# A change to a kernel

A Trainium2 kernel in raw Bass. Each change is traced through the code before it is run; then its result is given, and at the end why.

## The inputs

From the reference program:

~~~python
D_MODEL = 1024
BATCH = 1
SEQ = 512
DEPTH = 2
MIX_WIDTH = D_MODEL
A_HEADS = 6
A_QK_DIM = 32
A_V_DIM = 2 * A_QK_DIM
A_WIDTH = A_HEADS * A_V_DIM
POOL_WINDOWS = (2, 4, 8, 16)
POOL_GROUP_DIM = 64
POOL_GROUPS = len(POOL_WINDOWS)
POOL_WIDTH = POOL_GROUPS * POOL_GROUP_DIM
C_HEADS = 6
C_KV_GROUPS = 2
C_HEADS_PER_GROUP = C_HEADS // C_KV_GROUPS
C_HEAD_DIM = 64
C_WIDTH = C_HEADS * C_HEAD_DIM
C_KV_WIDTH = C_KV_GROUPS * C_HEAD_DIM
CMP_BLOCK = 32
CMP_STRIDE = 16
SEL_BLOCK = 64
N_SEL = 16
WINDOW = 512
N_BRANCH = 3
FORCED_SCORE = 1.0e4
D_FF = 4 * D_MODEL
ROPE_THETA = 10000.0
LN_EPS = 1e-5
RMS_EPS = 1e-6
ALPHA = (2 * DEPTH) ** 0.25
BETA = (8 * DEPTH) ** -0.25
Q_BLOCK = 128
NSA_Q_BLOCK = 64
N_IN = sum(IN_SPLITS)
kernel_name = "hymba_diffattn_pool_nsa_deepnorm"
_drawn_inputs = setup_inputs
def setup_inputs(seed: int = 0) -> dict:
    key = jax.random.key(seed)
    ks = jax.random.split(key, 22)
    def nrm(k, shape, s):
        return jax.random.normal(k, shape, jnp.float32) * s
    return {
        'x': nrm(ks[0], (BATCH, SEQ, D_MODEL), 1.0),
        'w_in': nrm(ks[1], (DEPTH, D_MODEL, N_IN), D_MODEL ** -0.5),
        'lam_q1': nrm(ks[2], (DEPTH, A_QK_DIM), 0.1),
        'lam_k1': nrm(ks[3], (DEPTH, A_QK_DIM), 0.1),
        'lam_q2': nrm(ks[4], (DEPTH, A_QK_DIM), 0.1),
        'lam_k2': nrm(ks[5], (DEPTH, A_QK_DIM), 0.1),
        'subln_g': 1.0 + nrm(ks[6], (DEPTH, A_V_DIM), 0.02),
        'w_pool': nrm(ks[7], (DEPTH, POOL_GROUPS, POOL_GROUP_DIM, POOL_GROUP_DIM), POOL_GROUP_DIM ** -0.5),
        'pool_scale': 1.0 + nrm(ks[8], (DEPTH, POOL_WIDTH), 0.1),
        'cmp_pe_k': nrm(ks[9], (DEPTH, CMP_BLOCK, C_HEAD_DIM), 0.1),
        'cmp_pe_v': nrm(ks[10], (DEPTH, CMP_BLOCK, C_HEAD_DIM), 0.1),
        'w_cmp_k': nrm(ks[11], (DEPTH, CMP_BLOCK, C_HEAD_DIM, C_HEAD_DIM), (CMP_BLOCK * C_HEAD_DIM) ** -0.5),
        'w_cmp_v': nrm(ks[12], (DEPTH, CMP_BLOCK, C_HEAD_DIM, C_HEAD_DIM), (CMP_BLOCK * C_HEAD_DIM) ** -0.5),
        'w_out': nrm(ks[13], (DEPTH, MIX_WIDTH, D_MODEL), BETA * MIX_WIDTH ** -0.5),
        'ln1_g': 1.0 + nrm(ks[14], (DEPTH, D_MODEL), 0.02),
        'ln1_b': nrm(ks[15], (DEPTH, D_MODEL), 0.02),
        'w_up': nrm(ks[16], (DEPTH, D_MODEL, D_FF), D_MODEL ** -0.5),
        'w_down': nrm(ks[17], (DEPTH, D_FF, D_MODEL), BETA * D_FF ** -0.5),
        'ln2_g': 1.0 + nrm(ks[18], (DEPTH, D_MODEL), 0.02),
        'ln2_b': nrm(ks[19], (DEPTH, D_MODEL), 0.02),
    }
def setup_inputs(seed=0):
    import zlib
    import numpy as np
    out = dict(_drawn_inputs(seed))
    spreads = {}
    factors = {'lam_q1': 2.785,
     'lam_k1': 3.65,
     'lam_q2': 4.552,
     'subln_g': 8.0,
     'pool_scale': 2.735,
     'cmp_pe_k': 8.0,
     'cmp_pe_v': 3.469}
    for name, (base, spread) in spreads.items():
        noise = np.random.default_rng([zlib.crc32(name.encode()), seed]).standard_normal(out[name].shape)
        drawn = base * np.exp(spread * noise) if base else spread * noise
        out[name] = __import__('jax').numpy.asarray(drawn.astype(out[name].dtype))
    for name, factor in factors.items():
        out[name] = (out[name] * factor).astype(out[name].dtype)
    return out
~~~

## The kernel

This version passes the check below. Parts that the changes do not touch are left out, as marked.

~~~python
from contextlib import ExitStack
import numpy as np
from concourse import mybir
F32 = mybir.dt.float32
F32R = mybir.dt.float32r
BF16 = mybir.dt.bfloat16
ALU = mybir.AluOpType
ACT = mybir.ActivationFunctionType
AX = mybir.AxisListType
P = 128
SEQ, D, DEPTH = 512, 1024, 2
TT = SEQ // P
KT = D // P
A_HEADS, A_DQ, DV = 6, 32, 64
C_HEADS, HG = 6, 3
N_IN = 2578
GATES = 18
WINDOWS = (2, 4, 8, 16)
N_CMP = 31
ALPHA = (2 * DEPTH) ** 0.25
LN_EPS, RMS_EPS = 1e-5, 1e-6
A_SCALE, C_SCALE = A_DQ ** -0.5, 64 ** -0.5
NEG = -1.0e30
O_VA, O_U, O_QC, O_KCM, O_VCM, O_KSL, O_VSL, O_KWI, O_VWI, O_G = (
    768, 1152, 1408, 1792, 1920, 2048, 2176, 2304, 2432, 2560)
T_QA, T_KA, T_VCM, T_U, T_QC, T_KCM, T_KSL, T_KWI, T_END = 0, 384, 768, 896, 1152, 1536, 1664, 1792, 1920
V_A, V_SL, V_WI, V_END = 0, 384, 512, 640
PIECES = ((0, 768, True, T_QA), (O_VA, 384, False, V_A), (O_U, 256, "boxes", 0),
          (O_QC, 384, "by_half", T_QC),
          (O_KCM, 128, True, T_KCM), (O_VCM, 128, True, T_VCM), (O_KSL, 128, True, T_KSL),
          (O_VSL, 128, False, V_SL), (O_KWI, 128, True, T_KWI), (O_VWI, 128, False, V_WI), (O_G, GATES, None, 0))
Q_KA, Q_VCM, Q_U, Q_QC, Q_KCM, Q_KSL, Q_KWI = 3, 6, 7, 9, 12, 13, 14
TURN_EARLY = ((12, 4), (6, 5), (0, 6), (3, 7)), ((1, 0), (4, 1), (2, 2), (5, 3))
N_MLP = 16
PARAMS = 20
M_POOL, M_C, M_A = 0, 2, 5
MLP = (("up", 0), ("up", 1), ("up", 2), ("up", 3), ("down", 0), ("down", 1), ("up", 4), ("up", 5),
       ("down", 2), ("down", 3), ("up", 6), ("up", 7), ("down", 4), ("down", 5), ("down", 6), ("down", 7))
IN_COLS = (((0, 384),), ((384, 384),), ((O_KCM, 256),), ((O_QC, 384),), ((O_VA, 384),), ((O_KSL, 128), (O_KWI, 128), (O_G, GATES)),
           ((O_U, 256), (O_VSL, 128), (O_VWI, 128)))
IN_CHUNKS = len(IN_COLS)
LAST = IN_CHUNKS - 1
U_IN, U_LAST, U_OUT, U_MLP = 0, 4 * LAST, 4 * IN_CHUNKS, 4 * IN_CHUNKS + 8
UNITS = U_MLP + 4 * N_MLP
RING = 4
TURN_BANK = (4, 0)
PARTS = ((0, 1), (2,), (3,))
BOTH = 6
PAIR = 2 * len(PARTS)
TASKS_A = 3 * PAIR
TILES_C = (((2, 0), (0, 0)), ((2, 1), (0, 1)), ((1, 0), (1, 1)), ((3, 0),), ((3, 1),))
PAIR_C = len(TILES_C)
TASKS = TASKS_A + 3 * PAIR_C
LAST_BANK, P_BANK = 4, 5
LAST_AT = {0: (0, 1), 1: (2,), 2: (3,), 3: (4,), 4: (5,), 5: (6,), 6: (7,), 7: (8,), 8: (9,), 9: (10,), 10: (11,), 11: (12,),
           12: (13, 14), 13: (15,)}
LAST_COPIED = {2: 0, 6: 1, 10: 2, 14: 3}
V_BANK = (7, 4)
OUT_SPLIT = (20, 25, 26, 30)
OUT_LOW = (22, 26, 27, 32)
SIDE = {2: (("compress", 0, 5), ("turn", 9, 6)), 4: (("turn", 10, 5), ("turn", 11, 6)), 6: (("cmp_scores", 0, 5), ("cmp_scores", 1, 6)),
# ... lines 62 to 64 left out
SIDES = sum(len(v) for v in SIDE.values())
SIDE_FIRST = {t: sum(len(SIDE[v]) for v in SIDE if v < t) for t in SIDE}
SIDE_END = {t: SIDE_FIRST[t] + len(SIDE[t]) for t in SIDE}
K_ID, K_BLK = 0, 128
K_ROPE = 256
ROPE_W = 16 + 32 + 16 + 32 + 32 + 64 + 32 + 64
R_CAQ, R_SAQ, R_CAK, R_SAK, R_CCK, R_SCK, R_CCQ, R_SCQ = 0, 16, 48, 64, 96, 128, 192, 224
BAND = P + 16
K_BAND = K_ROPE + TT * ROPE_W
K_FIRST = K_BAND + 4 * BAND
K_CM = K_FIRST + 4 * P
K_CB = K_CM + TT
K_LAM = K_CB + TT * 32
K_HALF = K_LAM + 2 * DEPTH
K_END = K_HALF + 1
K_MASK = K_END
# ... lines 81 to 89 left out
    def table(dim):
        inv = np.float32(1.0) / np.float32(10000.0) ** (np.arange(0, dim, 2, dtype=np.float32) / np.float32(dim))
        ang = np.arange(SEQ, dtype=np.float32)[:, None] * inv[None, :].astype(np.float32)
        c, s = np.cos(ang)[t], np.sin(ang)[t]
        return c, np.concatenate([-s, s], -1)
# ... lines 95 to 113 left out
def task(t):
    if t < TASKS_A:
        tiles = [(i, t % 2) for i in PARTS[t // 2 % len(PARTS)]]
        pair = t // PAIR
    else:
        tiles = TILES_C[(t - TASKS_A) % PAIR_C]
        pair = (t - TASKS_A) // PAIR_C
    by_tile = sorted(tiles)
    return pair, [(by_tile.index((i, m)), i, m, P * (i + 1), P * sum(j + 1 for j, _ in tiles[:a])) for a, (i, m) in enumerate(tiles)]
def both_maps(t):
    tiles = task(t)[1]
    return len(tiles) == 2 and tiles[0][1] == tiles[1][1]
def task_width(t):
    return sum(n for _, _, _, n, _ in task(t)[1])
def turns(t):
    return t >= TASKS_A or t % 2 == 1
def turn_number(t):
    return t // 2 if t < TASKS_A else TASKS_A // 2 + t - TASKS_A
TURNS = turn_number(TASKS)
def pieces(u):
    if u < U_OUT:
        return len(IN_COLS[u // 4])
    return {U_OUT + 1: 2, U_OUT + 2: 3, U_OUT + 5: 2, U_OUT + 6: 3}.get(u, 1)
PER_LAYER = dict(
# ... lines 138 to 140 left out
    in_copied=IN_CHUNKS * TT, roped_a=TT, roped_m=TT, roped_c=TT, last_done=3, roped_k=TT, bank_done=3 * 3,
# ... lines 142 to 150 left out
CHUNKS = [("in", c) for c in range(IN_CHUNKS)] + [("out", 0), ("out", 1)] + list(MLP)
def build(nc, x, w_in, lam_q1, lam_k1, lam_q2, lam_k2, subln_g, w_pool, pool_scale, cmp_pe_k, cmp_pe_v,
          w_cmp_k, w_cmp_v, w_out, ln1_g, ln1_b, w_up, w_down, ln2_g, ln2_b, consts, out):
    ctx = ExitStack()
    with ctx:
        top = [16512]
        def at(name, offset, shape, dt=F32):
            return nc.alloc_sbuf_tensor_at(name, [P] + list(shape), dt, offset=offset)
        def room(nbytes):
            top[0] += nbytes
            return top[0] - nbytes
        def sb(name, shape, dt=F32):
            size = int(np.prod(shape)) * (2 if dt == BF16 else 4)
            return at(name, room((size + 31) // 32 * 32), shape, dt)
# ... lines 165 to 174 left out
        xt_hi, xt_lo = at("xt_hi", ra, [KT, SEQ], F32R), at("xt_lo", ra + 16384, [KT, SEQ], F32R)
# ... lines 176 to 217 left out
        ps = ctx.enter_context(nc.psum_tensor("ps", [P, 8, 512], F32))
        def probs_of(t):
            return probs_a[:, t % 3] if t < TASKS_A else probs[:, t % 2]
        def turned_of(t):
            return (pt_a if t < TASKS_A else p_t)[:, turn_number(t) % 2]
        def x_part(kt):
            return tmp[:, kt % 4 // 2, 256 * (kt % 2):256 * (kt % 2) + 256]
        def kept_of(col):
            if col < T_VCM:
                return proj_a, col
            return (proj_b, col - T_VCM) if col < T_KSL else (proj_k, col - T_KSL)
        def turned_source(q, tt):
            kept, col = kept_of(q * P)
            return kept[:, tt, col:col + P]
        def sem(name):
            return ctx.enter_context(nc.semaphore(name))
        def raw_landed(layer, u):
            before = layer * sum(pieces(v) for v in range(u % RING, UNITS, RING))
            return 16 * (before + sum(pieces(v) for v in range(u % RING, u + 1, RING)))
        def nth(name, layer, n):
            return layer * PER_LAYER[name] + n
# ... lines 239 to 252 left out
        s_unit_used = sem("unit_used")
# ... lines 254 to 263 left out
        s_in_copied = sem("in_copied")
        s_roped_a = sem("roped_a")
# ... lines 266 to 271 left out
        s_turned_act = sem("turned_act")
        s_turned_dve = sem("turned_dve")
# ... lines 274 to 309 left out
        def unit_width(u):
            kind, c = CHUNKS[u // 4]
            return sum(n for _, n in IN_COLS[c]) if kind == "in" else 512
        def unit_of(ring, u):
            return ring[:, u % RING].rearrange("p (k c) -> p k c", k=2)[:, :, 0:unit_width(u)]
# ... lines 315 to 329 left out
        def rotate(tensor_tensor, link, tt, parts):
            base = parts[0][0]
            flat = ktmp[:] if base >= T_KSL else tmp[:].rearrange("p a c -> p (a c)")
            kept, off = kept_of(base)
            off = base - off
            k = K_ROPE + ROPE_W * tt
            for col, heads, dim, _, sc in parts:
                w, half = heads * dim, dim // 2
                xv = kept[:, tt, col - off:col - off + w].rearrange("p (h a d) -> p h a d", a=2, d=half)
                tv = flat[:, col - base:col - base + w].rearrange("p (h a d) -> p h a d", a=2, d=half)
                for a in range(2):
                    s = kc[:, k + sc + a * half:k + sc + (a + 1) * half].unsqueeze(1).to_broadcast([P, heads, half])
                    last = tensor_tensor(tv[:, :, a, :], xv[:, :, 1 - a, :], s, ALU.mult)
            link(last)
            for col, heads, dim, cc, _ in parts:
                w, half = heads * dim, dim // 2
                c = kc[:, k + cc:k + cc + half].unsqueeze(1).to_broadcast([P, 2 * heads, half])
                xf = kept[:, tt, col - off:col - off + w].rearrange("p (h d) -> p h d", d=half)
                last = tensor_tensor(xf, xf, c, ALU.mult)
            link(last)
            total = sum(h * d for _, h, d, _, _ in parts)
            whole = kept[:, tt, base - off:base - off + total]
            return tensor_tensor(whole, whole, flat[:, 0:total], ALU.add)
        @block.sync
        def _(sp):
            sp.dma_start(xres[:, 0, 0:512], x[0, 0:P, 0:512]).then_inc(s_x_in[0], 16)
            def unit(layer, u):
# ... lines 357 to 374 left out
                else:
                    for hh in range(2):
                        r = 640 + 192 * hh
                        sp.dma_start(to[64 * hh:64 * hh + 64], w_out[layer, r:r + 128, cols].rearrange("(k p) c -> p k c", p=64)) \
                            .then_inc(s_raw[u % RING], 16)
            def parameters(layer, first, end):
                loads = []
                for n, a in enumerate((ln1_g, ln1_b, ln2_g, ln2_b)):
# ... lines 383 to 432 left out
        def _(pool):
            chain = [0]
            def link(ins):
                ins.then_inc(s_chain_pool, 1)
                chain[0] += 1
                pool.wait_ge(s_chain_pool, chain[0])
            def split(layer, a, b):
                for u in range(a, b):
                    g = layer * UNITS + u
                    pool.wait_ge(s_hi_ready, nth("hi_ready", layer, u + 1))
                    if g >= RING:
                        pool.wait_ge(s_unit_used, g - RING + 1)
                    nc.gpsimd.tensor_tensor(unit_of(w_lo, u), unit_of(raw, u), unit_of(w_hi, u).bitcast(F32),
                                            ALU.subtract).then_inc(s_lo_ready, 1)
            def rstd_of(layer, ln):
                for tt in range(TT):
                    pool.wait_ge(s_stats, nth("stats", layer, TT * ln + tt + 1))
                    nc.gpsimd.tensor_tensor(rstd[:, tt:tt + 1], mv[:, tt, 1:2], kc[:, K_HALF:K_HALF + 1], ALU.pow) \
                        .then_inc(s_rstd, 1)
# ... lines 452 to 468 left out
            for layer in range(DEPTH):
                split(layer, 4, U_LAST - 2)
                pool.wait_ge(s_const_in, 32)
                pool.wait_ge(s_turned_act, nth("turned_act", layer, 2))
                pool.wait_ge(s_par_ready, nth("par_ready", layer, 1))
                pool.wait_ge(s_value_weights, nth("value_weights", layer, 16))
                link(rows_to_compress(1))
                split(layer, U_LAST - 2, U_LAST)
                link(rows_to_compress(0))
                nc.gpsimd.memset(ktmp[:, 0:1], 0.0).then_inc(s_cmp_rows, 1)
                split(layer, U_LAST, U_OUT)
                def rope_k(tt):
                    pool.wait_ge(s_in_copied, nth("in_copied", layer, TT * (LAST - 1) + tt + 1))
                    rotate(nc.gpsimd.tensor_tensor, link, tt, ((T_KSL, 4, 64, R_CCK, R_SCK),)).then_inc(s_roped_k, 1)
                    pool.wait_ge(s_roped_k, nth("roped_k", layer, tt + 1))
                def over24(a):
                    return cst[:, a, :].rearrange("p (i s) -> p i s", i=TT).unsqueeze(3).to_broadcast([P, TT, 6, 32])
                pool.wait_ge(s_cmp_rows, nth("cmp_rows", layer, 1))
                for tt in range(TT):
                    rope_k(tt)
                pool.wait_ge(s_cmp_max, nth("cmp_max", layer, 1))
                nc.gpsimd.tensor_tensor(cmp_s, cmp_s, over24(0), ALU.subtract).then_inc(s_cmp_shifted, 1)
                pool.wait_ge(s_cmp_factor, nth("cmp_factor", layer, 1))
                nc.gpsimd.tensor_tensor(cmp_s, cmp_s, over24(3), ALU.mult).then_inc(s_cmp_probs, 1)
                split(layer, U_OUT + 4, U_MLP + 2)
# ... lines 494 to 499 left out
        def _(pe):
# ... lines 501 to 521 left out
            def gemm_halves(layer, ln, s, bank):
                up = CHUNKS[s][0] == "up"
                for half in range(2):
                    cols = slice(256 * half, 256 * half + 256)
                    banks = range(4) if up else (2 * half, 2 * half + 1)
                    steps = [(k, banks) for k in range(KT)]
                    if up and half == 0:
                        steps[0:2] = [(0, (0, 1, 2)), (1, (0, 1, 2)), (0, (3,)), (1, (3,))]
                    ready = 0
                    for k, some in steps:
                        u = 4 * s + k // 2
                        if k >= ready:
                            if half == 0 and k % 2 == 0:
                                pe.wait_ge(s_lo_ready, nth("lo_ready", layer, u + 1))
                                pe.wait_ge(s_hi_ready, nth("hi_ready", layer, u + 1))
                            pe.wait_ge(s_xt_ready, nth("xt_ready", layer, 2 * KT * ln + KT * half + k + 1))
                            ready = k + 1
                        for b in some:
                            if up and half == 0 and k == 0:
                                pe.wait_ge(s_out_added, nth("out_added", layer, b + 1))
                            if up:
                                last = products(s, k, b, bank, xt_hi, xt_lo, cols)
                            else:
                                last = products(s, k, b, bank, xt_hi, xt_lo)
                        if half and k % 2:
                            last.then_inc(s_unit_used, 1)
                        if half == 0 and k == 4:
                            turn_half(layer, ln, 1)
            def products(s, k, b, bank, a_hi, a_lo, cols=slice(0, SEQ)):
# ... lines 551 to 562 left out
                return mm(o, a_hi[:, k, c], wl, start=False, stop=end)
            def gemm(layer, s, bank, a_hi, a_lo, ready, units=range(4), by_bank=0, ahead=None, halfway=None, between=None):
                def unit_ready(q):
                    pe.wait_ge(s_lo_ready, nth("lo_ready", layer, 4 * s + q + 1))
                    pe.wait_ge(s_hi_ready, nth("hi_ready", layer, 4 * s + q + 1))
                for q in units:
                    if by_bank and q >= by_bank:
                        break
                    unit_ready(q)
                    for k in (2 * q, 2 * q + 1):
                        ready(k)
                        for b in range(4):
                            last = products(s, k, b, bank, a_hi, a_lo)
                    last.then_inc(s_unit_used, 1)
                    if q == 1 and halfway:
                        halfway()
                if by_bank:
                    for b in range(4):
                        for k in range(2 * by_bank, KT):
                            if b == 0:
                                if k % 2 == 0:
                                    unit_ready(k // 2)
                                ready(k)
                            last = products(s, k, b, bank, a_hi, a_lo)
                            if b == 3 and k % 2:
                                last.then_inc(s_unit_used, 1)
                            if b == 3 and k == 5 and ahead:
                                ahead()
                        if b < 3:
                            last.then_inc(s_bank_done, 1)
                        if b < 2 and between:
                            between(b)
# ... lines 595 to 608 left out
            def scores_of_both(layer, t):
                if t:
                    pe.wait_ge(s_exped, nth("exped", layer, t))
                pair, tiles = task(t)
                masks([ps[:, bank, :] for bank in range(4)], tiles)
                for _, i, _, n, at_ in tiles:
                    for m in range(2):
                        for hh in range(2):
                            r = 32 * (2 * hh + m)
                            last = mm(ps[:, 2 * m + hh, at_:at_ + n], qa[pair][r:r + 32, i * P:n], ka[r:r + 32, pair, 0:n],
                                      start=False, stop=True, skip_group_check=True)
                last.then_inc(s_scores, 2)
# ... lines 621 to 645 left out
            def turn_p(layer, t):
                pe.wait_ge(s_probs, nth("probs", layer, t + 1))
                pe.wait_ge(s_p_copied, nth("p_copied", layer, turn_number(t)))
                if t == 1:
                    pe.wait_ge(s_in_copied, nth("in_copied", layer, TT * LAST))
                if t < TASKS_A and t - 1 in SIDE:
                    pe.wait_ge(s_side_emptied, nth("side_emptied", layer, SIDE_END[t - 1]))
                for hh in range(2):
                    for j in range(task_width(t) // P):
                        last = nc.tensor.transpose(ps[:, P_BANK + hh, j * P:(j + 1) * P], probs_of(t)[:, hh, j * P:(j + 1) * P], ident)
                last.then_inc(s_p_turned, 1)
            def values(layer, t):
# ... lines 658 to 662 left out
                elif t == TASKS_A:
                    pe.wait_ge(s_in_copied, nth("in_copied", layer, TT * IN_CHUNKS))
                    pe.wait_ge(s_oa_squared, nth("oa_squared", layer, 3))
                elif t == TASKS_A + PAIR_C:
# ... lines 667 to 692 left out
            def side(layer, t):
                if SIDE_FIRST[t]:
                    pe.wait_ge(s_side_emptied, nth("side_emptied", layer, SIDE_FIRST[t]))
                for kind, c, bank in SIDE[t]:
                    side_step(layer, kind, c, bank)
            def side_step(layer, kind, c, bank):
# ... lines 699 to 737 left out
                else:
                    pe.wait_ge(s_cmp_probs, nth("cmp_probs", layer, 1))
                    pe.wait_ge(s_in_copied, nth("in_copied", layer, TT * IN_CHUNKS))
                    for i in range(2):
                        for m, rl in ((0, P), (1, 64)):
                            o = 256 * i + 128 * m
                            src = cmp_s[:, 2 * c + i, 4 * m:4 * m + rl // 32, :].rearrange("p s n -> p (s n)")
                            last = nc.tensor.transpose(ps[0:rl, bank, o:o + P], src, ident)
                last.then_inc(s_side_ready, 1)
            def turn_early(layer, n):
                pe.wait_ge(s_roped_a, nth("roped_a", layer, TT))
                if n == 0:
                    pe.wait_ge(s_roped_m, nth("roped_m", layer, TT))
                    pe.wait_ge(s_in_copied, nth("in_copied", layer, 4 * TT))
                else:
                    pe.wait_ge(s_in_copied, nth("in_copied", layer, 5 * TT))
                for q, bank in TURN_EARLY[n]:
                    for tt in range(TT):
                        last = nc.tensor.transpose(ps[:, bank, tt * P:(tt + 1) * P], turned_source(q, tt), ident)
                    last.then_inc(s_turned, 1)
            def last_chunk(layer, n):
                b, q = n // 4, n % 4
                if q == 0:
                    pe.wait_ge(s_in_copied, nth("in_copied", layer, TT * LAST + b if b else TT * (LAST - 1) + 1))
                for k in (2 * q, 2 * q + 1):
                    if b == 0 and k % 2 == 0:
                        pe.wait_ge(s_lo_ready, nth("lo_ready", layer, U_LAST + k // 2 + 1))
                        pe.wait_ge(s_hi_ready, nth("hi_ready", layer, U_LAST + k // 2 + 1))
                    last = products(LAST, k, b, LAST_BANK - b, xt_hi, xt_lo)
                    if b == 3 and k % 2:
                        last.then_inc(s_unit_used, 1)
                    elif k == KT - 1:
                        last.then_inc(s_last_done, 1)
            pe.wait_ge(s_ident_in, 16)
            for layer in range(DEPTH):
                if layer == 0:
                    turn_half(0, 0, 0)
                for k, s in enumerate(range(LAST)):
                    if k >= 2:
                        pe.wait_ge(s_in_copied, nth("in_copied", layer, TT * (k - 1)))
                    if k == 2:
                        pe.wait_ge(s_par_ready, nth("par_ready", layer, 1))
                    if k == LAST - 1:
                        pe.wait_ge(s_turned_act, nth("turned_act", layer, 2))
                        pe.wait_ge(s_turned_dve, nth("turned_dve", layer, 2))
                    def turn_parameters():
                        pe.wait_ge(s_params, nth("params", layer, PER_LAYER["params"]))
                        pe.wait_ge(s_xt_ready, nth("xt_ready", layer, 2 * KT))
                        pe.wait_ge(s_in_copied, nth("in_copied", layer, 1))
                        nc.tensor.transpose(ps[:, 0, 0:32], ln_raw[0:32, :], ident[0:32, 0:32])
                        for n in range(2):
                            last = nc.tensor.transpose(ps[:, 0, 32 + 32 * n:64 + 32 * n], pe_raw[0:32, n, :], ident[0:32, 0:32])
                        last.then_inc(s_par_turned, 1)
                    def first_scores(t):
                        if t == 0:
                            pe.wait_ge(s_masks, 1)
                            pe.wait_ge(s_turned_dve, nth("turned_dve", layer, 4))
                            pe.wait_ge(s_turned_act, nth("turned_act", layer, 4))
                            scores_of_both(layer, 0)
                    if k == 0:
                        gemm_halves(layer, 0, s, 0)
                    else:
                        gemm(layer, s, 4 * (k % 2), xt_hi, xt_lo, lambda kt: None, by_bank=2 if k == LAST - 1 else 0,
                             halfway=(lambda: turn_early(layer, k - 4)) if k >= 4 else turn_parameters if k == 1 else None,
                             between=first_scores if k == LAST - 1 else None)
                def mixed(k):
                    if k == M_POOL:
                        pe.wait_ge(s_pool_mixed, nth("pool_mixed", layer, 2))
                    elif k >= M_A:
                        pe.wait_ge(s_oa_mixed, nth("oa_mixed", layer, k - M_A + 1))
                    elif k >= M_C:
                        pe.wait_ge(s_oc_mixed, nth("oc_mixed", layer, k - M_C + 1))
                def first_of_out(layer, t):
                    pe.wait_ge(s_exped, nth("exped", layer, t + 1))
                    pe.wait_ge(s_lo_ready, nth("lo_ready", layer, U_OUT + 1))
                    pe.wait_ge(s_hi_ready, nth("hi_ready", layer, U_OUT + 1))
                    for k in range(2):
                        mixed(k)
                        for b in (2 * (t % 2), 2 * (t % 2) + 1):
                            last = products(IN_CHUNKS, k, b, 0, mt_hi, mt_lo)
                    if t == TASKS - 1:
                        last.then_inc(s_unit_used, 1)
                def second_of_out(layer, k):
                    pe.wait_ge(s_lo_ready, nth("lo_ready", layer, U_OUT + 2))
                    pe.wait_ge(s_hi_ready, nth("hi_ready", layer, U_OUT + 2))
                    mixed(k)
                    for b in range(4):
                        last = products(IN_CHUNKS, k, b, 0, mt_hi, mt_lo)
                    if k == 3:
                        last.then_inc(s_unit_used, 1)
                for t in range(TASKS):
                    if t < 2 * BOTH - 2 and t % 2:
# ... lines 830 to 851 left out
                for k in range(N_MLP):
# ... lines 853 to 859 left out
                    else:
                        g = c // 2
                        a = (he_hi, he_lo) if g % 2 == 0 else (mt_hi, mt_lo)
                        gemm(layer, IN_CHUNKS + 2 + k, 4 * ((k + 1) % 2), *a,
                             lambda kt: pe.wait_ge(s_hid_ready, nth("hid_ready", layer, 8 * g + kt + 1)), by_bank=0 if k < N_MLP - 1 else 2 if layer < DEPTH - 1 else 1,
                             ahead=(lambda: turn_half(layer + 1, 0, 0)) if layer < DEPTH - 1 else None)
        @block.scalar
        def _(act):
            A = nc.scalar.activation
            done = [0]
            def split_to(layer, end):
                for u in range(done[0], min(end, UNITS)):
                    g = layer * UNITS + u
                    act.wait_ge(s_raw[u % RING], raw_landed(layer, u))
                    if g >= RING:
                        act.wait_ge(s_unit_used, g - RING + 1)
                    A(unit_of(w_hi, u), unit_of(raw, u), ACT.Copy).then_inc(s_hi_ready, 1)
                done[0] = max(done[0], min(end, UNITS))
            def scale_x(layer, ln, half, tiles=range(KT)):
                gi = 2 if ln == 0 else 0
                for kt in tiles:
                    s = 2 * KT * ln + KT * half + kt
                    act.wait_ge(s_xt_turned, nth("xt_turned", layer, KT * ln + 4 * half + kt // 2 + 1))
                    if KT * half + kt >= 4:
                        act.wait_ge(s_xt_ready, nth("xt_ready", layer, s - 3))
                    A(x_part(kt), ps[:, TURN_BANK[ln] + kt // 2, 256 * (kt % 2):256 * (kt % 2) + 256], ACT.Identity,
                      scale=lnp[:, gi, kt:kt + 1], bias=lnp[:, gi + 1, kt:kt + 1]).then_inc(s_xt_scaled, 1)
            def split_and_scale(layer, ln, u):
                split_to(layer, u + (2 if layer or ln else 1))
                scale_x(layer, ln, 0, (0, 1))
                if layer == 0 and ln == 0:
                    split_to(layer, 2)
                scale_x(layer, ln, 0, (2, 3))
                split_to(layer, u + 3)
                scale_x(layer, ln, 0, (4, 5))
                split_to(layer, u + 4)
                scale_x(layer, ln, 0, (6, 7))
                scale_x(layer, ln, 1)
            def copy_in(layer, k, b):
                bank = LAST_BANK if k == LAST else 4 * (k % 2) + b
                at_ = 0
                for c0, wide in IN_COLS[k]:
                    for o, n, turn, to in PIECES:
                        lo, hi = max(o, c0), min(o + n, c0 + wide)
                        if lo >= hi:
                            continue
                        from_ = ps[:, bank, at_ + lo - c0:at_ + hi - c0]
                        to += lo - o
                        if turn is None:
                            last = A(gates[:, b, :], from_, ACT.Exp, scale=-1.0)
                            continue
                        if turn == "boxes":
                            last = A(boxes[:, :, b, :], from_.rearrange("p (c d) -> p c d", c=2), ACT.Copy)
                            continue
                        kept, to = kept_of(to) if turn else (proj_v, to)
                        to = kept[:, b, to:to + hi - lo]
                        if turn == "by_half":
                            to = to.rearrange("p (j g d) -> p g j d", j=HG, g=2)
                            from_ = from_.rearrange("p (g j d) -> p g j d", j=HG, g=2)
                        last = A(to, from_, ACT.Copy)
                    at_ += wide
                last.then_inc(s_in_copied, 1)
            def copy_early(layer, n):
                act.wait_ge(s_turned, nth("turned", layer, n + 1))
                q, bank = TURN_EARLY[n // 4][n % 4]
                to = ka[:, q - Q_KA, :] if q < Q_VCM else kvcm[:, 0 if q == Q_KCM else 1, :]
                A(to, ps[:, bank, :], ACT.Copy).then_inc(s_turned_act, 1)
            act.dma_start(ident, consts[:, K_ID:K_ID + P]).then_inc(s_ident_in, 16)
            act.dma_start(xres[:, 1, 0:512], x[0, P:2 * P, 0:512]).then_inc(s_x_in[1], 16)
            act.dma_start(xres[:, 1, 512:D], x[0, P:2 * P, 512:D]).then_inc(s_x_rest[1], 16)
            act.wait_ge(s_ones, 1)
            A(rstd[:, 0:1], lams[:, 6:7], ACT.Copy)
            for layer in range(DEPTH):
                done[0] = 0
                split_and_scale(layer, 0, 0)
                act.wait_ge(s_const_in, 32)
                for n in range(1, U_LAST - 1):
                    if n == 6:
                        act.wait_ge(s_par_turned, nth("par_turned", layer, 1))
                        A(lnp[:].rearrange("p a k -> p (a k)"), ps[:, 0, 0:32], ACT.Copy)
                        A(pe_t[:].rearrange("p a l -> p (a l)"), ps[:, 0, 32:96], ACT.Copy).then_inc(s_par_ready, 1)
                    split_to(layer, n + RING)
                    if n == 18:
                        copy_early(layer, 0)
                        copy_early(layer, 1)
                        act.wait_ge(s_lam_dot, nth("lam_dot", layer, 1))
                        A(lams[:, 2:4], lams[:, 0:2], ACT.Exp).then_inc(s_lam_exp, 1)
                    if n >= 4 and n % 4 < 2:
                        act.wait_ge(s_unit_used, nth("unit_used", layer, n // 4 * 4))
                        copy_in(layer, n // 4 - 1, 2 * (n % 4))
                        copy_in(layer, n // 4 - 1, 2 * (n % 4) + 1)
                copy_early(layer, 5)
                copy_early(layer, 7)
                def side(t):
                    for n, (kind, c, bank) in enumerate(SIDE[t]):
                        if kind in ("turn", "box", "compress", "cmp_turn") or (kind == "square_sums" and c == 0):
                            act.wait_ge(s_side_ready, nth("side_ready", layer, SIDE_FIRST[t] + n + 1))
                            side_step(kind, c, ps[:, bank, :])
# ... lines 958 to 989 left out
                def copy_p(t):
                    n, turn = task_width(t), turn_number(t)
                    act.wait_ge(s_p_turned, nth("p_turned", layer, turn + 1))
                    if turn >= 2:
                        act.wait_ge(s_pv, nth("pv", layer, turn - 1))
                    A(turned_of(t)[:, :, 0:n], ps[:, P_BANK:P_BANK + 2, 0:n], ACT.Copy).then_inc(s_p_copied, 1)
                def oc_high(pair):
                    act.wait_ge(s_pv, nth("pv", layer, turn_number(TASKS_A + PAIR_C * (pair + 1))))
                    A(mt_hi[:, M_C + pair], ps[:, V_BANK[pair % 2], :], ACT.Copy).then_inc(s_oc_hi, 1)
# ... lines 999 to 1004 left out
                split_to(layer, U_OUT - 1)
                act.wait_ge(s_unit_used, nth("unit_used", layer, U_LAST))
                copy_in(layer, LAST - 1, 3)
                split_to(layer, U_OUT)
                for t in range(TASKS):
# ... lines 1010 to 1019 left out
                    if t in LAST_COPIED:
# ... lines 1021 to 1023 left out
                        else:
                            act.wait_ge(s_unit_used, nth("unit_used", layer, U_OUT))
                        copy_in(layer, LAST, b)
                    if t - 1 in SIDE:
# ... lines 1028 to 1053 left out
                for k in range(N_MLP):
# ... lines 1055 to 1059 left out
                    for b in range(4):
                        split_to(layer, U_MLP + 4 * k + b + RING)
                        if kind == "up":
                            g, f = c // 2, 4 * (c % 2) + b
                            if g >= 2 and f == 0:
                                used = U_MLP + 4 * (MLP.index(("down", 2 * (g - 2) + 1)) + 1)
                                act.wait_ge(s_unit_used, nth("unit_used", layer, used))
                            act.wait_ge(s_mlp_evac, nth("mlp_evac", layer, 4 * (k - 1) + b + 1))
                            A((mt_hi if g % 2 else he_hi)[:, f], tmp[:, f % 2], ACT.Copy).then_inc(s_hid_hi, 1)
        @block.vector
        def _(dve):
            V = nc.vector
            chain = [0]
            def link(ins):
                ins.then_inc(s_chain_dve, 1)
                chain[0] += 1
                dve.wait_ge(s_chain_dve, chain[0])
            def split_x(layer, ln, half, tiles=range(KT)):
                cols = slice(256 * half, 256 * half + 256)
                for kt in tiles:
                    dve.wait_ge(s_xt_scaled, nth("xt_scaled", layer, 2 * KT * ln + KT * half + kt + 1))
                    link(V.tensor_copy(xt_hi[:, kt, cols], x_part(kt)))
                    V.tensor_tensor(xt_lo[:, kt, cols], x_part(kt), xt_hi[:, kt, cols].bitcast(F32), ALU.subtract) \
                        .then_inc(s_xt_ready, 1)
            def low_unit(layer, u):
                g = layer * UNITS + u
                if g:
                    dve.wait_ge(s_lo_ready, nth("lo_ready", layer, u))
                dve.wait_ge(s_hi_ready, nth("hi_ready", layer, u + 1))
                if g >= RING:
                    dve.wait_ge(s_unit_used, g - RING + 1)
                V.tensor_tensor(unit_of(w_lo, u), unit_of(raw, u), unit_of(w_hi, u).bitcast(F32), ALU.subtract) \
                    .then_inc(s_lo_ready, 1)
            def affine_rows(layer, ln):
                dve.wait_ge(s_rows, nth("rows", layer, 32 * (ln + 1)))
                for tt in range(TT):
                    link(V.tensor_tensor(xres[:, tt], xres[:, tt], rows[:, 0], ALU.mult))
                    last = V.tensor_tensor(xres[:, tt], xres[:, tt], rows[:, 1], ALU.add)
                    if ln:
                        last.then_inc(s_out_normed, 1)
                    elif tt == TT - 1:
                        last.then_inc(s_rows_used, 1)
            def half_stats(tt, half):
                return V.bn_stats(bst[:, tt, half, :], xres[:, tt, 512 * half:512 * half + 512])
            def normalise(layer, ln, tt):
                dve.wait_ge(s_rstd, nth("rstd", layer, TT * ln + tt + 1))
                V.tensor_scalar(xres[:, tt], xres[:, tt], mv[:, tt, 0:1], rstd[:, tt:tt + 1], ALU.subtract, ALU.mult) \
                    .then_inc(s_x_normed, 1)
            def finish_rows(layer, ln, add):
# ... lines 1109 to 1111 left out
                def sums_of(tt):
                    if tt < 3:
                        dve.wait_ge(s_bank_done, nth("bank_done", layer, 3 * (ln + 1) + tt + 1))
                    else:
                        dve.wait_ge(s_unit_used, nth("unit_used", layer, UNITS if ln else U_OUT + 8))
                    add(tt)
                    link(half_stats(tt, 1))
                    link(V.bn_aggr(mv[:, tt, :], bst[:, tt].rearrange("p a s -> p (a s)")))
                    V.tensor_scalar(mv[:, tt, 1:2], mv[:, tt, 1:2], LN_EPS, None, ALU.add).then_inc(s_stats, 1)
                def scale_and_shift(tt, parts=1):
                    dve.wait_ge(s_rstd, nth("rstd", layer, TT + tt + 1))
                    dve.wait_ge(s_out_centred, tt + 1)
                    n = D // parts
                    for c in range(0, D, n):
                        xs = xres[:, tt, c:c + n]
                        V.scalar_tensor_tensor(xs, xs, rstd[:, tt:tt + 1], rows[:, 1, c:c + n], ALU.mult, ALU.add).then_inc(s_out_last, 1)
# ... lines 1128 to 1158 left out
            for layer in range(DEPTH):
# ... lines 1160 to 1184 left out
                V.tensor_scalar(subg[:, 1:2], subg[:, 0:1], kc[:, K_LAM + 2 * layer + 1:K_LAM + 2 * layer + 2], None, ALU.mult)
                dve.wait_ge(s_in_copied, nth("in_copied", layer, 2 * TT))
                for tt in range(TT):
                    rotate(V.tensor_tensor, link, tt, ((T_QA, 12, 32, R_CAQ, R_SAQ), (T_KA, 12, 32, R_CAK, R_SAK))).then_inc(s_roped_a, 1)
                    dve.wait_ge(s_roped_a, nth("roped_a", layer, tt + 1))
                dve.wait_ge(s_in_copied, nth("in_copied", layer, 3 * TT))
                for tt in range(TT):
                    rotate(V.tensor_tensor, link, tt, ((T_KCM, 2, 64, R_CCK, R_SCK),)).then_inc(s_roped_m, 1)
                    dve.wait_ge(s_roped_m, nth("roped_m", layer, tt + 1))
                dve.wait_ge(s_in_copied, nth("in_copied", layer, 4 * TT))
                def copy_early(n):
                    q, bank = TURN_EARLY[n // 4][n % 4]
                    dve.wait_ge(s_turned, nth("turned", layer, n + 1))
                    V.tensor_copy(qa[q][:] if q < Q_KA else ka[:, q - Q_KA, :], ps[:, bank, :]).then_inc(s_turned_dve, 1)
                for tt in range(TT):
                    if tt == TT - 1:
                        copy_early(2)
                        copy_early(3)
                    rotate(V.tensor_tensor, link, tt, ((T_QC, 6, 64, R_CCQ, R_SCQ),)).then_inc(s_roped_c, 1)
                    dve.wait_ge(s_roped_c, nth("roped_c", layer, tt + 1))
                dve.wait_ge(s_lam_exp, nth("lam_exp", layer, 1))
# ... lines 1206 to 1209 left out
                def negative_max(t):
                    dve.wait_ge(s_scores, nth("scores", layer, t + 1))
                    b = 2 * (t % 2)
                    tiles = task(t)[1]
                    if both_maps(t):
                        n = tiles[0][3]
                        last = V.tensor_reduce(negmax[:, t % 2], ps[:, b:b + 2, 0:2 * n].rearrange("p h (m n) -> p m h n", m=2),
                                               AX.X, ALU.max, negate=True)
                    else:
                        for a, _, _, n, at_ in tiles:
                            last = V.tensor_reduce(negmax[:, t % 2, a, :], ps[:, b:b + 2, at_:at_ + n], AX.X, ALU.max, negate=True)
                    last.then_inc(s_negmax, 1)
                def side(t):
                    for n, (kind, c, bank) in enumerate(SIDE[t]):
                        if kind in ("cmp_scores", "pool") or (kind == "square_sums" and c):
                            dve.wait_ge(s_side_ready, nth("side_ready", layer, SIDE_FIRST[t] + n + 1))
                            side_step(kind, c, ps[:, bank, :])
# ... lines 1227 to 1270 left out
                def oc_low(pair):
                    dve.wait_ge(s_oc_hi, nth("oc_hi", layer, pair + 1))
                    V.tensor_tensor(mt_lo[:, M_C + pair], ps[:, V_BANK[pair % 2], :], mt_hi[:, M_C + pair].bitcast(F32),
                                    ALU.subtract).then_inc(s_oc_mixed, 1)
                negative_max(0)
                for t in range(TASKS):
# ... lines 1277 to 1297 left out
                    if t == 4:
                        dve.wait_ge(s_in_copied, nth("in_copied", layer, TT * LAST))
                        link(V.tensor_scalar(gates[:], gates[:], 1.0, None, ALU.add))
                        link(V.reciprocal(gates[:], gates[:]))
# ... lines 1302 to 1316 left out
                def oa_low(c):
                    dve.wait_ge(s_oa_hi, nth("oa_hi", layer, c + 1))
                    V.tensor_tensor(mt_lo[:, M_A + c], oa[:, c], mt_hi[:, M_A + c].bitcast(F32), ALU.subtract) \
                        .then_inc(s_oa_mixed, 1)
# ... lines 1321 to 1327 left out
                def add_bank(tt, half, bank, alpha):
                    xs = xres[:, tt, 512 * half:512 * half + 512]
                    if alpha:
                        return V.scalar_tensor_tensor(xs, xs, ALPHA, ps[:, bank + tt, :], ALU.mult, ALU.add)
                    return V.tensor_tensor(xs, xs, ps[:, bank + tt, :], ALU.add)
# ... lines 1333 to 1336 left out
                def add_second(tt):
                    add_bank(tt, 1, 4, True).then_inc(s_out_added, 1)
                    dve.wait_ge(s_out_added, nth("out_added", layer, tt + 1))
# ... lines 1340 to 1350 left out
                        def low(b):
                            f = 4 * (c % 2) + b
                            dve.wait_ge(s_hid_hi, nth("hid_hi", layer, 4 * c + b + 1))
                            V.tensor_tensor(lo[:, f], tmp[:, f % 2], hi[:, f].bitcast(F32), ALU.subtract) \
                                .then_inc(s_hid_ready, 1)
# ... lines 1356 to 1367 left out
                        def add(tt):
                            add_bank(tt, half, bank, g == 0).then_inc(s_mlp_evac, 1)
                            dve.wait_ge(s_mlp_evac, nth("mlp_evac", layer, 4 * k + tt + 1))
# ... lines 1371 to 1377 left out
INPUTS = ("x", "w_in", "lam_q1", "lam_k1", "lam_q2", "lam_k2", "subln_g", "w_pool", "pool_scale", "cmp_pe_k",
          "cmp_pe_v", "w_cmp_k", "w_cmp_v", "w_out", "ln1_g", "ln1_b", "w_up", "w_down", "ln2_g", "ln2_b")
def kernel(**inputs):
# ... lines 1381 to 1384 left out
    for name in INPUTS + ("consts",):
        a = np.ascontiguousarray(shape_constants() if name == "consts" else inputs[name])
        arrays[f"in_{name}"] = a
        args.append(nc.dram_tensor(f"in_{name}", a.shape, mybir.dt.from_np(a.dtype), kind="ExternalInput").ap())
    args.append(nc.dram_tensor("out_x", (1, SEQ, D), F32, kind="ExternalOutput").ap())
# ... lines 1390 to 1393 left out
~~~

## The check

Each version is built for the chip and then run in the instruction-level simulator with its race detector on. The run must end, and the outputs must be finite and agree with the reference within bounds. A version can fail by a data race, a semaphore race, a deadlock, NaN or inf, wrong values, a read of memory that it has not written, or a refusal by the build. The simulator fills memory that was never written with NaN and refuses most reads of bytes that still belong to an earlier tile. The race detector takes semaphore waits and drains, with what follows from them, as order. Queue order serves between TensorE's matmuls and transposes, except in the row-tile case below; on another engine it does not order a compute instruction's write after an earlier compute instruction's read, whatever the distance. It also counts as data races, when nothing orders them, two engines on one PSUM bank and 32-partition quadrant, reads included; two matmuls from different row tiles of one tiling mode into one bank and quadrant; and two Pool instructions in which different Q7 cores both read or both write the same 16 partitions, the cores being counted from each operand's start partition. A wait on an engine's compute instruction covers its earlier compute instructions. Most reads of SBUF or PSUM bytes last written under another tensor's name are refused, padding included.

## Change 1, to the kernel above

~~~diff
--- before.py
+++ after.py
@@ -30,16 +30,17 @@
           (O_KCM, 128, True, T_KCM), (O_VCM, 128, True, T_VCM), (O_KSL, 128, True, T_KSL),
           (O_VSL, 128, False, V_SL), (O_KWI, 128, True, T_KWI), (O_VWI, 128, False, V_WI), (O_G, GATES, None, 0))
 Q_KA, Q_VCM, Q_U, Q_QC, Q_KCM, Q_KSL, Q_KWI = 3, 6, 7, 9, 12, 13, 14
-TURN_EARLY = ((12, 4), (6, 5), (0, 6), (3, 7)), ((1, 0), (4, 1), (2, 2), (5, 3))
+TURN_EARLY = (12, 0), (6, 1), (0, 2), (3, 3), (1, 0), (4, 1), (2, 2), (5, 3)
 N_MLP = 16
 PARAMS = 20
 M_POOL, M_C, M_A = 0, 2, 5
 MLP = (("up", 0), ("up", 1), ("up", 2), ("up", 3), ("down", 0), ("down", 1), ("up", 4), ("up", 5),
        ("down", 2), ("down", 3), ("up", 6), ("up", 7), ("down", 4), ("down", 5), ("down", 6), ("down", 7))
-IN_COLS = (((0, 384),), ((384, 384),), ((O_KCM, 256),), ((O_QC, 384),), ((O_VA, 384),), ((O_KSL, 128), (O_KWI, 128), (O_G, GATES)),
+IN_COLS = (((0, 384),), ((384, 384),), ((O_KCM, 384), (O_KWI, 128)), ((O_QC, 384), (O_G, GATES)), ((O_VA, 384),),
            ((O_U, 256), (O_VSL, 128), (O_VWI, 128)))
 IN_CHUNKS = len(IN_COLS)
 LAST = IN_CHUNKS - 1
+IN_BANK = (0, 4, 0, 4, 4)
 U_IN, U_LAST, U_OUT, U_MLP = 0, 4 * LAST, 4 * IN_CHUNKS, 4 * IN_CHUNKS + 8
 UNITS = U_MLP + 4 * N_MLP
 RING = 4
@@ -478,7 +479,7 @@
                 nc.gpsimd.memset(ktmp[:, 0:1], 0.0).then_inc(s_cmp_rows, 1)
                 split(layer, U_LAST, U_OUT)
                 def rope_k(tt):
-                    pool.wait_ge(s_in_copied, nth("in_copied", layer, TT * (LAST - 1) + tt + 1))
+                    pool.wait_ge(s_in_copied, nth("in_copied", layer, TT * 2 + tt + 1))
                     rotate(nc.gpsimd.tensor_tensor, link, tt, ((T_KSL, 4, 64, R_CCK, R_SCK),)).then_inc(s_roped_k, 1)
                     pool.wait_ge(s_roped_k, nth("roped_k", layer, tt + 1))
                 def over24(a):
@@ -744,14 +745,16 @@
                             src = cmp_s[:, 2 * c + i, 4 * m:4 * m + rl // 32, :].rearrange("p s n -> p (s n)")
                             last = nc.tensor.transpose(ps[0:rl, bank, o:o + P], src, ident)
                 last.then_inc(s_side_ready, 1)
-            def turn_early(layer, n):
-                pe.wait_ge(s_roped_a, nth("roped_a", layer, TT))
-                if n == 0:
+            def turn_early(layer, first, end):
+                if first == 0:
                     pe.wait_ge(s_roped_m, nth("roped_m", layer, TT))
-                    pe.wait_ge(s_in_copied, nth("in_copied", layer, 4 * TT))
+                    pe.wait_ge(s_in_copied, nth("in_copied", layer, 3 * TT))
+                elif first == 2:
+                    pe.wait_ge(s_roped_a, nth("roped_a", layer, TT))
+                    pe.wait_ge(s_turned_act, nth("turned_act", layer, 2))
                 else:
-                    pe.wait_ge(s_in_copied, nth("in_copied", layer, 5 * TT))
-                for q, bank in TURN_EARLY[n]:
+                    pe.wait_ge(s_turned_dve, nth("turned_dve", layer, 2))
+                for q, bank in TURN_EARLY[first:end]:
                     for tt in range(TT):
                         last = nc.tensor.transpose(ps[:, bank, tt * P:(tt + 1) * P], turned_source(q, tt), ident)
                     last.then_inc(s_turned, 1)
@@ -778,8 +781,8 @@
                     if k == 2:
                         pe.wait_ge(s_par_ready, nth("par_ready", layer, 1))
                     if k == LAST - 1:
-                        pe.wait_ge(s_turned_act, nth("turned_act", layer, 2))
-                        pe.wait_ge(s_turned_dve, nth("turned_dve", layer, 2))
+                        turn_early(layer, 2, 6)
+                        pe.wait_ge(s_in_copied, nth("in_copied", layer, TT * k))
                     def turn_parameters():
                         pe.wait_ge(s_params, nth("params", layer, PER_LAYER["params"]))
                         pe.wait_ge(s_xt_ready, nth("xt_ready", layer, 2 * KT))
@@ -797,8 +800,9 @@
                     if k == 0:
                         gemm_halves(layer, 0, s, 0)
                     else:
-                        gemm(layer, s, 4 * (k % 2), xt_hi, xt_lo, lambda kt: None, by_bank=2 if k == LAST - 1 else 0,
-                             halfway=(lambda: turn_early(layer, k - 4)) if k >= 4 else turn_parameters if k == 1 else None,
+                        halves = {LAST - 2: (0, 2), LAST - 1: (6, 8)}
+                        gemm(layer, s, IN_BANK[k], xt_hi, xt_lo, lambda kt: None, by_bank=2 if k == LAST - 1 else 0,
+                             halfway=(lambda: turn_early(layer, *halves[k])) if k in halves else turn_parameters if k == 1 else None,
                              between=first_scores if k == LAST - 1 else None)
                 def mixed(k):
                     if k == M_POOL:
@@ -896,7 +900,7 @@
                 scale_x(layer, ln, 0, (6, 7))
                 scale_x(layer, ln, 1)
             def copy_in(layer, k, b):
-                bank = LAST_BANK if k == LAST else 4 * (k % 2) + b
+                bank = LAST_BANK if k == LAST else IN_BANK[k] + b
                 at_ = 0
                 for c0, wide in IN_COLS[k]:
                     for o, n, turn, to in PIECES:
@@ -921,7 +925,7 @@
                 last.then_inc(s_in_copied, 1)
             def copy_early(layer, n):
                 act.wait_ge(s_turned, nth("turned", layer, n + 1))
-                q, bank = TURN_EARLY[n // 4][n % 4]
+                q, bank = TURN_EARLY[n]
                 to = ka[:, q - Q_KA, :] if q < Q_VCM else kvcm[:, 0 if q == Q_KCM else 1, :]
                 A(to, ps[:, bank, :], ACT.Copy).then_inc(s_turned_act, 1)
             act.dma_start(ident, consts[:, K_ID:K_ID + P]).then_inc(s_ident_in, 16)
@@ -939,9 +943,10 @@
                         A(lnp[:].rearrange("p a k -> p (a k)"), ps[:, 0, 0:32], ACT.Copy)
                         A(pe_t[:].rearrange("p a l -> p (a l)"), ps[:, 0, 32:96], ACT.Copy).then_inc(s_par_ready, 1)
                     split_to(layer, n + RING)
-                    if n == 18:
+                    if n == 14:
                         copy_early(layer, 0)
                         copy_early(layer, 1)
+                    if n == 18:
                         act.wait_ge(s_lam_dot, nth("lam_dot", layer, 1))
                         A(lams[:, 2:4], lams[:, 0:2], ACT.Exp).then_inc(s_lam_exp, 1)
                     if n >= 4 and n % 4 < 2:
@@ -1193,7 +1198,7 @@
                     dve.wait_ge(s_roped_m, nth("roped_m", layer, tt + 1))
                 dve.wait_ge(s_in_copied, nth("in_copied", layer, 4 * TT))
                 def copy_early(n):
-                    q, bank = TURN_EARLY[n // 4][n % 4]
+                    q, bank = TURN_EARLY[n]
                     dve.wait_ge(s_turned, nth("turned", layer, n + 1))
                     V.tensor_copy(qa[q][:] if q < Q_KA else ka[:, q - Q_KA, :], ps[:, bank, :]).then_inc(s_turned_dve, 1)
                 for tt in range(TT):
~~~

### Trace

1. The diff, hunk by hunk.
   - `TURN_EARLY` becomes flat: eight (q, bank) pairs on banks 0, 1, 2, 3, 0, 1, 2, 3.
   - `IN_COLS` drops to six chunks. KSL and KWI join chunk 2 and the gates join chunk 3. `IN_BANK = (0, 4, 0, 4, 4)` is new.
   - Derived values: LAST 6→5, U_LAST 24→20, U_OUT 28→24, U_MLP 36→32, UNITS 100→96.
   - `rope_k` waits `in_copied` at `TT * 2 + tt + 1`.
   - `turn_early(layer, first, end)` keeps the wait on `roped_a` only at `first == 2` and takes over the waits on `turned_act` and `turned_dve`.
   - At `k == LAST - 1` (k = 4), PE now runs `turn_early(layer, 2, 6)` and then waits `in_copied` at `TT * k`.
   - The gemm call takes its bank from `IN_BANK`; the halfway turns sit at k = 3 and k = 4.
   - `copy_in` takes its bank from `IN_BANK`; both `copy_early` functions use the flat index; ACT's first two copies move from n = 18 to n = 14.

2. Chunk contents. Chunk 2 is columns 1792..2175 plus 2304..2431, which is 384 + 128 = 512 wide, one bank and the ring's width. In `copy_in`, the overlaps are KCM, VCM and KSL at bank offsets 0, 128, 256 and KWI at 384. Chunk 3 is 402 wide, with QC at 0 and the gates at 384. All stay inside 512 fp32. `pieces(u)` follows `len(IN_COLS[u // 4])`, giving 2 for chunks 2 and 3 and 3 for chunk 5. The DMA side (`unit`, `unit_source`) is left out and is not guessed at. The column map closes.

3. `turn_early(0, 2)` in the middle of k = 3. Would banks 0 and 1 still hold chunk 2? PE waits `in_copied` 12, which covers all four chunk 2 copies, and `roped_m` 4, which covers KCM's rotation. The gemm itself writes banks 4..7, where chunk 1 was copied by `in_copied` 8 (`TT * (k - 1)`). ACT reads the turns at n = 14, after `split_to(18)`, whose highest unit 17 asks for `unit_used` 14, that is units 0..13, exactly PE's count at halfway. No conflict, and no cycle here.

4. Pool. `split(layer, 4, U_LAST - 2)` now covers units 4..17, then waits `turned_act` 2. PE needs low parts 14 and 15 to finish k = 3 and 16, 17 for k = 4's first half; all lie in that range before the `turned_act` wait. `rope_k` asks for 9..12 copies, which belong to chunk 2, where KSL and KWI now live. `rows_to_compress` is left out. The printed order holds.

5. `turn_early(2, 6)` before k = 4. Banks 2 and 3 were emptied of chunk 2 (`in_copied` 12, waited by `k >= 2`). Banks 0 and 1 get q = 1 and q = 4 after `turned_act` 2, meaning ACT has read the KCM and VCM turns. Sources q = 0, 3, 1, 4 lie in `proj_a`, closed by `roped_a` 4. For `turn_early(6, 8)`, banks 2 and 3 are reused after `turned_dve` 2, which counts DVE's `copy_early(2)` and `copy_early(3)`. Safe as to banks.

6. Scores. `first_scores` writes banks 0..3 after `turned_dve` 4 and `turned_act` 4; with ACT taking turns 0, 1, 5, 7 and DVE the other four, every turn has been read by then. DVE's copies of 4 and 6 fall in lines left out, but the flat order of q is unchanged. This access closes.

7. The new wait `pe.wait_ge(s_in_copied, nth("in_copied", layer, TT * k))`. With k = 4 and layer 0 the value is 16: all of chunk 3 copied, so that gemm 4 may overwrite banks 4..7. Question: can ACT deliver copies 15 and 16 before gemm 4 begins? ACT's loop body runs `split_to(layer, n + RING)` first and the `copy_in` pair later. Chunk 3 is copied at n = 16 (tiles 0, 1) and n = 17 (tiles 2, 3).

8. Running ACT by hand in layer 0.
   - `split_and_scale` ends with `split_to(layer, 4)`, so `done[0]` is 4. Each trip n then adds unit n + 3.
   - n = 14: unit 17, needs `unit_used` 14. Then the two early copies.
   - n = 15: unit 18, needs `unit_used` 15. n % 4 is 3, so no copy.
   - n = 16: unit 19, needs `unit_used` 16 (`g - RING + 1` = 19 - 4 + 1). Then it waits `unit_used` 16 again and copies tiles 0 and 1; `in_copied` becomes 14.
   - n = 17: `split_to(layer, 21)` takes unit 20 and executes `act.wait_ge(s_unit_used, 17)` before any copy of tiles 2 and 3.

9. Who raises `s_unit_used` to 17? `gemm_halves` gives 4 for chunk 0; each gemm gives one per unit, so chunks 1..3 end at 16. The seventeenth is `last.then_inc(s_unit_used, 1)` for unit 16, the first unit of gemm 4. PE issues gemm 4 only after its `in_copied` 16 wait. PE's queue cannot pass that wait, and the printed code has no other increment at that point.

10. Is there a way out? Could unit 20 already be split, so that n = 17 skips the wait? `done[0]` is 20 after n = 16, so `range(20, 21)` runs. Could copies from elsewhere raise `in_copied` from 14? Its only increment is at the end of `copy_in`, called by the same stuck ACT stream. Could the old ordering explain it away? Previously each gemm's `in_copied` wait was `TT * (k - 1)`, a chunk two back, because the bank halves alternated; with chunks 3 and 4 both on bank 4 the wait now names the chunk just finished, while ACT still wants one unit of the next chunk consumed first. The cycle is real: ACT waits for unit 16 to be used, and PE waits for ACT's copies 15 and 16.

11. The other engines at that moment. DVE waits `in_copied` 16 before rotating QC, so it stops too. Pool can go on only to units whose predecessors PE has used, and then stops. None of them increments either semaphore in the cycle.

12. Remaining places, briefly. Layer 1 rewrites `proj_k` and `gates` earlier than before, but is not reached. Before the stall, steps 3 to 5 show bank reuse ordered by semaphores, and no uninitialised source is read by the turns. Wrong output values cannot surface, since no output is written.

13. Weighing. The cycle between ACT's `split_to` at n = 17 and PE's `in_copied` 16 wait holds on every schedule and lies in layer 0. Nothing earlier in the printed code fails. The forecast is a deadlock.

Verdict before the run: it deadlocks (chance of passing: 3 in 100).

### Result

The version deadlocked.

~~~text
DeadlockException: Deadlock detected!
simulate(): machine quiescent with 22 timeline(s) still parked — deadlock:
  core 0 I-10749: parked on SemWait { wait: SyncWait { sync_type: semaphore, id: 132, ant_name: Some("in_copied"), wait_mode: sem_ge_imm, wait_value: Some(16), wait_reg: None }, receive_overhead_ns: 7 }
  core 0 I-1832: parked on SemWait { wait: SyncWait { sync_type: semaphore, id: 132, ant_name: Some("in_copied"), wait_mode: sem_ge_imm, wait_value: Some(16), wait_reg: None }, receive_overhead_ns: 12 }
  core 0 I-201: parked on SemWait { wait: SyncWait { sync_type: semaphore, id: 120, ant_name: Some("lo_ready"), wait_mode: sem_ge_imm, wait_value: Some(21), wait_reg: None }, receive_overhead_ns: 0 }
  core 0 I-695: parked on SemWait { wait: SyncWait { sync_type: semaphore, id: 119, ant_name: Some("hi_ready"), wait_mode: sem_ge_imm, wait_value: Some(21), wait_reg: None }, receive_overhead_ns: 8 }
[cut]
~~~

## Trying a fix

Steps 7 to 9 found it: the two `in_copied` 16 waits are PE's and DVE's; `hi_ready` and `lo_ready` 21 await unit 20. The message is cut before ACT's `unit_used` 17. The repair must put chunk 3's last copies ahead of unit 20's split.

~~~diff
--- before.py
+++ after.py
@@ -943,4 +943,8 @@
                         A(lnp[:].rearrange("p a k -> p (a k)"), ps[:, 0, 0:32], ACT.Copy)
                         A(pe_t[:].rearrange("p a l -> p (a l)"), ps[:, 0, 32:96], ACT.Copy).then_inc(s_par_ready, 1)
+                    if n >= 4 and n % 4 < 2:
+                        act.wait_ge(s_unit_used, nth("unit_used", layer, n // 4 * 4))
+                        copy_in(layer, n // 4 - 1, 2 * (n % 4))
+                        copy_in(layer, n // 4 - 1, 2 * (n % 4) + 1)
                     split_to(layer, n + RING)
                     if n == 14:
@@ -950,8 +954,4 @@
                         act.wait_ge(s_lam_dot, nth("lam_dot", layer, 1))
                         A(lams[:, 2:4], lams[:, 0:2], ACT.Exp).then_inc(s_lam_exp, 1)
-                    if n >= 4 and n % 4 < 2:
-                        act.wait_ge(s_unit_used, nth("unit_used", layer, n // 4 * 4))
-                        copy_in(layer, n // 4 - 1, 2 * (n % 4))
-                        copy_in(layer, n // 4 - 1, 2 * (n % 4) + 1)
                 copy_early(layer, 5)
                 copy_early(layer, 7)
~~~

At n = 17 ACT now waits only for `unit_used` 16, makes copies 15 and 16, and then asks for 17, which gemm 4 can supply. Every earlier pair of copies needs only units already split, so no new cycle appears. The remaining risk is what the stall hid: `proj_k` is written earlier and may share bytes with a buffer in left-out lines, and left-out waits may assume seven chunks. A pass is somewhat likelier than a failure. Chance of passing: 66 in 100.

The patched version passed the check.

The run confirms that the cycle is gone and that nothing it hid fails the check; the patched version was not run on a chip. The patch cures the fault and keeps the six chunks and the bank plan. It also puts every other pair of copies in that loop ahead of its trip's split, where only n = 17 needed it, so those splits now queue behind copies. The forecast's worries about `proj_k` and seven chunks were guesses at left-out lines.

## Why change 1 failed

The deciding rule is plain wait order in the code: an engine's stream cannot pass a wait, so a count that it owes must not stand behind progress that needs that count. Before the change alternate banks left one chunk of slack, which hid that ACT splits ahead before it copies. A chip would hang too: the Trainium skill's page on debugging hangs names unsatisfiable semaphore waits as a cause.

The trace in hindsight. The forecast was right. Steps 7 to 9 decided it and hold, and step 10 rightly shuts the exits, since `done[0]` is 20 and only `copy_in` raises `in_copied`.

ACT's parked line is not in the shown part, so that half rests on the code; the patched version, which changes only ACT's order, bears it out by passing. Step 2 left the DMA loads and step 4 left `rows_to_compress` open as unprinted; step 6 relied on DVE copies in omitted lines. The pass shows that these stop nothing in the simulator.

To carry over. When a change gives consecutive chunks the same PSUM banks and so tightens the wait before the next matmuls to the chunk just finished, run the evacuating engine's loop in issue order and check that no wait for the next chunk's progress stands before the last copy.
